# A change to a kernel

A Trainium2 kernel in raw Bass. Each change is traced through the code before it is run; then its result is given, and at the end why.

## The inputs

From the reference program:

~~~python
D_MODEL = 1024
BATCH = 1
SEQ = 1024
DEPTH = 1
CHUNK = 64
Q_BLOCK = 128
EPS = 1e-6
POOL_WIDTH = D_MODEL // 4
POOL_WINDOWS = (2, 4, 8, 16)
POOL_GROUPS = len(POOL_WINDOWS)
POOL_GROUP = POOL_WIDTH // POOL_GROUPS
GLA_WIDTH = D_MODEL // 4
GLA_HEADS = 4
GLA_HEAD_DIM = GLA_WIDTH // GLA_HEADS
GLA_GATE_RANK = 16
GLA_TAU = 16.0
FOX_WIDTH = D_MODEL - POOL_WIDTH - GLA_WIDTH
FOX_HEAD_DIM = 64
FOX_HEADS = FOX_WIDTH // FOX_HEAD_DIM
D_FF = ((-(-8 * D_MODEL // 3)) + 255) // 256 * 256
IN_SIZES = (POOL_WIDTH,
            GLA_WIDTH, GLA_WIDTH, GLA_WIDTH, GLA_WIDTH,
            GLA_GATE_RANK,
            FOX_WIDTH, FOX_WIDTH, FOX_WIDTH,
            FOX_HEADS)
IN_WIDTH = sum(IN_SIZES)
CTX_LEN = 256
GRID_W = 64
N_MIXERS = 3
N_ATTN = (DEPTH + 2) // N_MIXERS
N_FNET = (DEPTH + 1) // N_MIXERS
N_RWKV = DEPTH // N_MIXERS
NORM_EPS = 1e-6
DA_HEADS = 8
DA_HEAD_DIM = D_MODEL // DA_HEADS // 2
ROPE_BASE = 10000.0
SUBLN_EPS = 1e-5
FN_GROUPS = 8
def setup_inputs(seed=0):
    out = dict(first_inputs(seed))
    for name, value in second_inputs(seed + 1).items():
        if name != "x":
            out[name + "_2"] = value
    return out
def setup_inputs(seed=0):
    import zlib
    import numpy as np
    out = dict(_drawn_inputs(seed))
    spreads = {}
    factors = {'ln1': 3.414,
     'b_a': 3.943,
     'gla_gn': 8.0,
     'ln2': 4.226,
     'ln_f': 2.736,
     'ctx_2': 4.021,
     'c_ctx_2': 2.996,
     'norm_gain_2': 8.0,
     'ada_b_2': 3.912,
     'final_gain_2': 7.858,
     'da_lam_q_2': 8.0,
     'da_lam_k_2': 8.0,
     'da_subln_gain_2': 22.206}
    for name, (base, spread) in spreads.items():
        noise = np.random.default_rng([zlib.crc32(name.encode()), seed]).standard_normal(out[name].shape)
        drawn = base * np.exp(spread * noise) if base else spread * noise
        out[name] = jnp.asarray(drawn.astype(out[name].dtype))
    for name, factor in factors.items():
        out[name] = (out[name] * factor).astype(out[name].dtype)
    return out
~~~

## The kernel

This version passes the check below. Parts that the changes do not touch are left out, as marked.

~~~python
import math
from collections import namedtuple
from contextlib import ExitStack
import numpy as np
import concourse.bass as bass
from concourse import mybir
F32 = mybir.dt.float32
F32R = mybir.dt.float32r
U32 = mybir.dt.uint32
ACT = mybir.ActivationFunctionType
ALU = mybir.AluOpType
AX = mybir.AxisListType
P = 128
D = 1024
KT = D // P
SEQ = 1024
NT = SEQ // P
HALF = SEQ // 2
# ... lines 19 to 37 left out
class Steps:
    def __init__(self, eng, sem, per=0, i=0):
        self.eng, self.sem, self.base, self.n, self.per = eng, sem, i * per, 0, per
# ... lines 41 to 48 left out
class Core:
    def __init__(self, nc, ctx, dram):
        self.nc, self.ctx, self.d, self.sems = nc, ctx, dram, []
        self.hh_at = next_place(nc)
        self.hh = self.sb("h_hi", [P, KT, SEQ], F32R)
        self.hl_at = next_place(nc)
        self.hl = self.sb("h_lo", [P, KT, SEQ], F32R)
        self.wh_at = next_place(nc)
        self.wh = self.sb("w_hi", [P, 2, D], F32R)
        at = self.wl_at = nc.sbuf_base
        self.wl = self.sb("w_lo", [P, 2, D], F32R)
        assert nc.sbuf_base - at == 8 * D
        self.wraw = nc.alloc_sbuf_tensor_at("w_whole", [P, 2, D], F32, offset=at)
        self.cols = self.sb("cols_sb", [P, NCOLS], F32)
        self.ident = self.sb("ident", [P, P], F32)
        self.mods = self.sb("mods", [P, ADA_TILES, 2], F32)
        self.eps = self.sb("eps_col", [P, 2], F32)
        self.neglam = self.sb("neglam", [P, 1], F32)
        self.subg = self.sb("subg", [P, 1], F32)
        self.psum = ctx.enter_context(nc.psum_tensor("psum", [P, 8 * 512], F32))
        self.ps = [self.psum[:, i * 512:(i + 1) * 512] for i in range(8)]
    def sb(self, name, shape, dt):
        return self.ctx.enter_context(self.nc.sbuf_tensor(name, shape, dt))
    def sem(self, name):
        self.sems.append(self.nc.alloc_semaphore(name))
        return self.sems[-1]
# ... lines 75 to 78 left out
class Phase:
    def __init__(self, core, name):
        self.core, self.name, self.stack = core, name, ExitStack()
# ... lines 82 to 86 left out
    def sb(self, name, shape, dt):
        return self.stack.enter_context(self.core.nc.sbuf_tensor(f"{self.name}_{name}", shape, dt))
    def sem(self, name):
        return self.core.sem(f"{self.name}_{name}")
class Weights:
    def __init__(self, ph, core, bufs, last, pieces, raws=2):
        self.in_place = raws == 0
        self.raw = core.wraw if self.in_place else ph.sb("w_raw", [P, raws, D], F32)
        self.raw_of = [b % max(raws, 1) if raws else b for b in range(2)]
        self.core, self.bufs, self.last, self.pieces = core, bufs, last, pieces
        self.loaded = [ph.sem(f"w_loaded{b}") for b in range(2)]
        self.hi = [ph.sem(f"w_hi{b}") for b in range(2)]
        self.lo = [ph.sem(f"w_lo{b}") for b in range(2)]
        self.piece_done = ph.sem("piece_done")
        self.uses = [max(bufs.count(b), 1) for b in range(2)]
# ... lines 102 to 104 left out
    def load(self, sync, i, c, src):
        b = self.bufs[c]
        if self.in_place:
            self.wait_free(sync, i, c)
        elif self.raw.shape[1] == 2:
            sync.wait_ge(self.lo[b], self.nth(i, c) + 1)
        elif c:
            sync.wait_ge(self.lo[self.bufs[c - 1]], self.nth(i, c - 1) + 2)
        else:
            final = len(self.bufs) - 1
            before = self.bufs[final]
            sync.wait_ge(self.lo[before], self.nth(i, final) + 2 - self.uses[before])
        sync.dma_start(self.raw[:, self.raw_of[b], :], src).then_inc(self.loaded[b], 16)
    def wait_free(self, eng, i, c):
        b = self.bufs[c]
        before = [x for x in range(c) if self.bufs[x] == b]
# ... lines 121 to 125 left out
    def round_hi(self, act, i, c):
        b = self.bufs[c]
        act.wait_ge(self.loaded[b], self.nth(i, c) * 16 + 16)
        if not self.in_place:
            self.wait_free(act, i, c)
        act.activation(self.core.wh[:, b, :], self.raw[:, self.raw_of[b], :], ACT.Copy).then_inc(self.hi[b], 1)
# ... lines 132 to 134 left out
    def subtract_lo(self, pool, i, c):
        b = self.bufs[c]
        pool.wait_ge(self.hi[b], self.nth(i, c) + 1)
        pool.tensor_tensor(self.core.wl[:, b, :], self.raw[:, self.raw_of[b], :], self.core.wh[:, b, :].bitcast(F32),
                           ALU.subtract).then_inc(self.lo[b], 1)
    def start_pieces(self, pe):
        pe.sem_inc(self.piece_done, self.pieces)
    def wait_tile(self, pe, i, c):
        b = self.bufs[c]
        pe.wait_ge(self.lo[b], self.nth(i, c) + 2)
    def contract(self, pe, c, out, hi, lo, at, n, k):
        b = self.bufs[c]
        wh, wl = self.core.wh[:, b, k * P:(k + 1) * P], self.core.wl[:, b, k * P:(k + 1) * P]
        rh, rl = hi[:, k, at:at + n], lo[:, k, at:at + n]
        pe.matmul(out, wh, rh, start=(k == 0), stop=False)
        pe.matmul(out, wh, rl, start=False, stop=False)
        last = pe.matmul(out, wl, rh, start=False, stop=(k == KT - 1))
        if k == KT - 1:
            last.then_inc(self.piece_done, 1)
# ... lines 154 to 158 left out
class GatedScores:
    def __init__(self, ph):
        self.q_hi = ph.sb("q_hi_twice", [P, 2, SEQ], F32R)
        self.q_lo = ph.sb("q_lo_and_gates", [P, 2, SEQ], F32R)
        self.k = ph.sb("k_hi_lo", [P, 2, SEQ], F32R)
        self.k_hi = ph.sb("k_hi_and_gates", [P, 2, SEQ], F32R)
        self.rows = [slice(z * DH, (z + 1) * DH) for z in range(2)]
# ... lines 166 to 191 left out
class Transposes:
    def __init__(self, ph, core, y, hi, lo, groups, width, gain, bias=None, first_bank=0, slots=None, tmp=None):
        self.core, self.y, self.hi_t, self.lo_t = core, y, hi, lo
        self.groups, self.width, self.gain, self.bias = groups, width, gain, bias
        self.bank, self.slots = (lambda n: core.ps[first_bank + n % 4]), slots or groups * width
        self.ready = ph.sem("y_ready")
        self.turned = ph.sem("h_turned")
        self.hi = ph.sem("h_hi")
        self.lo = ph.sem("h_lo")
        self.tmp_done = ph.sem("h_tmp") if bias else None
        self.tmp = tmp if tmp is not None else ph.sb("h_tmp", [P, 2, width * P], F32) if bias else None
    def pe(self, pe, g, ks=range(KT)):
        if 0 in ks:
            pe.wait_ge(self.ready, g + 1)
# ... lines 206 to 220 left out
    def dve(self, dve, g, ks=range(KT)):
        w = self.width * P
        for k in ks:
            n = g * KT + k
            dve.wait_ge(self.hi, n + 1)
            src, hi, lo = self.bank(n)[:, 0:w], self.hi_t[:, k, g * w:(g + 1) * w], self.lo_t[:, k, g * w:(g + 1) * w]
            if self.bias:
# ... lines 228 to 232 left out
                dve.tensor_tensor(lo, self.tmp[:, n % 2, :], hi.bitcast(F32), ALU.subtract).then_inc(self.lo, 1)
            else:
                dve.scalar_tensor_tensor(lo, src, self.gain(k), hi.bitcast(F32), ALU.mult, ALU.subtract)\
                   .then_inc(self.lo, 1)
# ... lines 237 to 275 stand in the diff
    GATES = DH
    def gate_parts(self, b):
        w = self.core.wh[:, b, :].rearrange("p (k c) -> p k c", k=KT)
# ... lines 279 to 290 stand in the diff
    def contract_gates(self, pe, tile, out, at, k):
        w = self.core.wh[:, tile[0], k * P:(k + 1) * P]
        pe.matmul(out, w, self.core.hh[:, k, at:at + HALF], start=(k == 0), stop=False)
        last = pe.matmul(out, w, self.core.hl[:, k, at:at + HALF], start=False, stop=(k == KT - 1))
# ... lines 295 to 301 stand in the diff
        wh, wl = self.core.wh[:, b, k * P:(k + 1) * P], self.core.wl[:, b, k * P:(k + 1) * P]
        rh, rl = self.core.hh[:, k, at:at + HALF], self.core.hl[:, k, at:at + HALF]
        pe.matmul(out, wh, rh, start=(k == 0), stop=False)
        pe.matmul(out, wh, rl, start=False, stop=False)
        last = pe.matmul(out, wl, rh, start=False, stop=(k == KT - 1))
        if k == KT - 1:
            last.then_inc(self.piece_done, 1)
def mixers(core, mix, mix_at, gates):
# ... lines 310 to 315 stand in the diff
    units = [[(u // KT, u % KT) for u in range(sum(COUNT[:t]), sum(COUNT[:t + 1]))] for t in range(SLOTS)]
# ... lines 317 to 323 left out
    EARLY_BANK = (7, 5, 7, 1, 7, 1, 7, 1)
    HALVES = 2 * len(RowProjection.PARTLY)
# ... lines 326 to 329 left out
    with Phase(core, "fox") as ph, Phase(core, "gla") as pg, Phase(core, "gate") as pa, Phase(core, "in") as pi:
# ... lines 331 to 336 left out
        v_hi_part = lambda j: v_parts[:, 4 * j:4 * j + 4, 0:4:3, :]
        v_lo_part = lambda j: v_parts[:, 4 * j:4 * j + 4, 1:3, :]
        v_of = lambda h, kt: v[:, (2 * kt + h) * P:(2 * kt + h + 1) * P]
        st = ph.sb("next_qkv", [P, 3, SEQ], F32)
# ... lines 341 to 384 left out
        wa = st[0:16, 2, 0:2 * P]
        cst = st[:, 0, 0:P]
        lamr = st[:, 1, 0:4 * DH].rearrange("p (r c) -> p r c", c=DH)
        lam = st[:, 1, 4 * DH:4 * DH + 8]
        y = mix
        junk = (kd, qx)
        gates_hi = v[:, SEQ:2 * SEQ]
        key_rest, query_rest = la[:, 0, :], la[:, 1, :]
# ... lines 393 to 399 stand in the diff
        s_xp = [ph.sem(f"x_again{t}") for t in range(HALVES // 2)]
        s_early_lo, s_early_mm, s_early_sum, s_early_st = (ph.sem(n) for n in ("early_lo", "early_mm", "early_sum", "early_stored"))
        tr = Transposes(pi, core, y, core.hh, core.hl, 2, 4, lambda k: core.cols[:, C_LN1 + k:C_LN1 + k + 1])
# ... lines 403 to 419 left out
        s_om, s_oev, s_sm, s_rs, s_y = (pg.sem(n) for n in ("o_mm", "o_act", "squares_mm", "rstd", "y_step"))
# ... lines 421 to 439 left out
        with nc.Block() as block:
            @block.sync
            def _(sync):
# ... lines 443 to 458 left out
                for f in range(2, ws.FRONT):
                    ws.load(sync, ws.front(f), d["w_in"][ws.SOURCE[f], :, :])
                    if f == 6:
                        sync.wait_ge(s_f, 4)
                        for r in GATE_ROWS:
# ... lines 464 to 474 stand in the diff
                    sync.dma_start(x_plus[n], d["x"][t, :, :]).then_inc(s_xp[n], 16)
                sync.wait_ge(s["scored"], PAIRS * UNITS)
# ... lines 477 to 484 left out
            def _(pool):
# ... lines 486 to 499 left out
                def pooled(c):
# ... lines 501 to 503 left out
                    step(pool.tensor_tensor(u[:, c, :], dst[:, :], u[:, c, :], ALU.subtract))
                    pool.sem_inc(s_pooled, 1)
                def body(i, more):
                    for slot in range(SLOTS):
                        h, qb = slot // 16, slot % 16
# ... lines 509 to 515 stand in the diff
                            n = (qb + 1) * P
                            pool.wait_ge(s["recips"], i * UNITS + h * 8 + qb + 1)
# ... lines 518 to 537 left out
                pool.dma_start(core.ident[:, :], d["shape_consts"][:, K_ID:K_ID + P]).then_inc(s_first, 16)
                pool.dma_start(core.cols[:, :], d["cols"]).then_inc(s_first, 16)
# ... lines 540 to 543 left out
                pool.wait_ge(tr.ready, 1)
                ws.subtract_gates(pool, ws.front(0))
                pool.dma_start(lamr, d["lam_rows"].partition_broadcast(P)).then_inc(s_lam_rows, 16)
                ws.subtract_lo(pool, ws.front(1))
# ... lines 548 to 551 left out
                for f in range(2, ws.FRONT):
                    ws.subtract_lo(pool, ws.front(f))
                    if f == 4:
                        pool.wait_ge(s_la, 4)
# ... lines 556 to 562 stand in the diff
                def table_of_roots():
                    act.wait_ge(s_step, 1)
# ... lines 565 to 573 left out
                def copy(p):
                    act.wait_ge(ws.piece_done, p + 1)
# ... lines 576 to 586 left out
                def absolute():
                    for n in range(4):
                        act.wait_ge(s_lm, n + 1)
                        act.activation(ab[:, n // 2, half(n)], ps[n][:, :], ACT.Abs,
                                       bias=core.cols[:, C_BA + n // 2:C_BA + n // 2 + 1]).then_inc(s_abs, 1)
# ... lines 592 to 606 left out
                def exps(pr):
# ... lines 608 to 613 left out
                    if pr:
                        act.wait_ge(s_om, 2)
# ... lines 616 to 619 left out
                def output_copies(pr, n):
                    act.wait_ge(s_om, 2 * pr + n + 1)
# ... lines 622 to 638 left out
                def stage(n, p, bank=PIECE_BANK):
                    act.wait_ge(ws.piece_done, ws.done(n, p))
                    act.activation(st[:, p // 2, half(p)], ps[bank][:, :], ACT.Copy).then_inc(s["staged"], 1)
                def q_hi(n, z):
                    act.wait_ge(s["staged"], 6 * n + 2)
                    qk.round_own_q(act, st[:, 0, :], z, DH ** -0.5).then_inc(s["q_hi"], 1)
                def k_hi(n, z):
# ... lines 646 to 654 stand in the diff
                    n = (qb + 1) * P
                    act.wait_ge(s["maxed"], t + 1)
# ... lines 657 to 671 left out
                def pool_copy(m):
                    act.wait_ge(ws.piece_done, ws.pool_done(m))
                    act.activation(u[:, m // 2, half(m)], ps[PIECE_BANK][:, :], ACT.Copy).then_inc(s_u, 1)
                def pool_scale(m):
                    c = m // 2
                    act.wait_ge(s_pm, m + 1)
                    act.activation(mix[:, c, half(m)], ps[MIX_BANK[m]][:, :], ACT.Copy,
                                   scale=core.cols[:, C_POOL + c:C_POOL + c + 1]).then_inc(s_u, 1)
                def early_act(slot):
                    if slot in ROUND_SLOTS:
                        ws.round_hi(act, ws.behind(ROUND_SLOTS.index(slot)))
                    else:
                        k = RowProjection.EARLY[EARLY_HI.index(slot)]
                        act.wait_ge(ws.piece_done, ws.pool_done(3))
                        act.activation(core.hh[:, k, :], mix[:, k, :], ACT.Copy).then_inc(s["feat_hi"], 1)
                def body(i, more):
                    for slot in range(SLOTS):
# ... lines 689 to 715 left out
                            q_hi(i + 1, slot - 24)
                        if slot in (26, 27):
# ... lines 718 to 729 stand in the diff
                table_of_roots()
                square(0)
# ... lines 732 to 736 left out
                ws.round_hi(act, ws.front(1))
# ... lines 738 to 790 left out
                ws.round_hi(act, ws.pair(0, 2, first=True))
# ... lines 792 to 796 left out
                k_hi(0, 1)
# ... lines 798 to 806 stand in the diff
                first = Steps(dve, s_step)
                f = Steps(dve, s_f)
                step = Steps(dve, s_dve)
                gate = Steps(dve, s["gate_rows"])
# ... lines 811 to 829 left out
                def arguments(pr):
# ... lines 831 to 835 left out
                    dve.tensor_tensor(chunks(kd[:, :]), at(CHUNK - 1), chunks(bc), ALU.subtract).then_inc(s_arg, 1)
# ... lines 837 to 855 left out
                def states(pr):
# ... lines 857 to 859 left out
                    for n in range(NCH - 1):
                        if n % 8 == 0:
                            dve.wait_ge(s_kv, 4 * pr + n // 4 + 2)
                        bank, c0 = ps[2 * (n // 8) + n % 2], n % 8 // 2 * P
# ... lines 864 to 901 left out
                def gate_rows(i, h):
                    qk.gates_of_queries(dve, h, gates[:, :], sel[:, 2 * i + h, :]).then_inc(s["f_rows"], 1)
                def q_lo(n, z):
                    dve.wait_ge(s["q_hi"], 2 * n + z + 1)
                    qk.copy_q(dve, z)
                    qk.rest_own_q(dve, st[:, 0, :], z, DH ** -0.5).then_inc(s["q_done"], 1)
# ... lines 908 to 916 stand in the diff
                        dve.wait_ge(s_xp[a // 2], 16)
# ... lines 918 to 927 left out
                def turned(i, h, g, kt):
# ... lines 929 to 931 left out
                    dve.tensor_tensor(turned_lo(g, kt)[:, c0:HALF], turn_bank(g, kt)[:, c0:HALF],
                                      turned_hi(g, kt)[:, c0:HALF].bitcast(F32), ALU.subtract).then_inc(s["pt_lo"], 1)
# ... lines 934 to 940 left out
                def body(i, more):
                    for slot in range(SLOTS):
# ... lines 943 to 952 left out
                        if not more and slot in EARLY_LO:
# ... lines 954 to 956 left out
                            dve.tensor_tensor(core.hl[:, k, :], mix[:, k, :], core.hh[:, k, :].bitcast(F32), ALU.subtract)\
# ... lines 958 to 962 left out
                        if j >= 8:
                            for kt in second_turns[j]:
# ... lines 965 to 983 stand in the diff
                first(dve.memset(core.eps[:, 1:2], SUB_EPS))
# ... lines 985 to 995 left out
                normalise(3).then_inc(tr.ready, 1)
# ... lines 997 to 1003 left out
                normalise(7).then_inc(tr.ready, 1)
# ... lines 1005 to 1028 left out
                for pr in range(2):
                    dve.tensor_tensor(la[:, pr, :], la[:, pr, :], ab[:, pr, :], ALU.subtract).then_inc(s_la, 1)
# ... lines 1031 to 1047 left out
                    q_lo(0, z)
                dve.wait_ge(s_spread, 16 * len(GATE_ROWS))
# ... lines 1050 to 1061 stand in the diff
                pe.sem_inc(s["pt_turned"], 12)
                pe.sem_inc(s["pv_done"], 2)
                def project(a, b):
                    for unit in range(a, b):
                        p, k = unit // KT, unit % KT
                        f, n = ws.piece(p)
                        tile = ws.front(f) if p < ws.FRONT_PIECES else ws.pair(0, (p - ws.FRONT_PIECES) // 2, first=True)
                        if k == 0:
# ... lines 1070 to 1075 left out
                            elif p >= ws.FRONT_PIECES + 2:
                                pe.wait_ge(s["staged"], p - ws.FRONT_PIECES - 1)
# ... lines 1078 to 1125 left out
                def outputs(pr, hf):
# ... lines 1127 to 1130 left out
                    for t in range(4 * hf, 4 * hf + 4):
# ... lines 1132 to 1136 left out
                        for h in range(2):
                            r = slice(h * DH, (h + 1) * DH)
                            last = pe.matmul(out[r, :], vt[:, t, r], att[:, h, t, :], start=False, stop=True)
                    last.then_inc(s_om, 1)
                def sums_of_squares(pr):
                    for n in range(2):
                        pe.wait_ge(s_oev, 4 * pr + 2 * n + 2)
# ... lines 1144 to 1164 stand in the diff
                    pe.wait_ge(s_u, 4 + m)
                    pe.matmul(ps[MIX_BANK[m]][:, :], wp[:, m // 2, :], u[:, m // 2, half(m)], start=True, stop=True)\
                      .then_inc(s_pm, 1)
                def early_product(a, n):
# ... lines 1169 to 1178 left out
                    f, w = slice(t * P, (t + 1) * P), slice(c * HALF, (c + 1) * HALF)
                    out, wh, wl = ps[EARLY_BANK[a]][:, :], core.wh[:, n, w], core.wl[:, n, w]
                    pe.matmul(out, core.hh[:, k, f], wh, start=(n == 0), stop=False)
                    pe.matmul(out, core.hh[:, k, f], wl, start=False, stop=False)
                    last = pe.matmul(out, core.hl[:, k, f], wh, start=False, stop=(n == 1))
                    if n == 1:
                        last.then_inc(s_early_mm, 1)
# ... lines 1186 to 1205 stand in the diff
                        n = min(HALF, keys - a)
                        at = score_at(qb) + a
                        out = core.psum[:, at:at + n]
                        qk.multiply(pe, out, h, c0, slice(a, a + n), stop=(a + n < keys))
                    pe.matmul(core.psum[:, at + n - P:at + n], idr[:, :], ngr[:, :], start=False, stop=True)\
                      .then_inc(s["scored"], 1)
                def turn_blocks(i, h, g, kt, blocks):
                    for b in blocks:
                        last = pe.transpose(turn_bank(g, kt)[:, b * P:(b + 1) * P],
                                            block_of(4 * g + b)[:, kt * P:(kt + 1) * P], core.ident[:, :])
# ... lines 1216 to 1244 left out
                def body(i, more):
# ... lines 1246 to 1248 left out
                    for slot in range(SLOTS):
# ... lines 1250 to 1254 left out
                        if slot == 5:
                            pe.wait_ge(s["v_done"], 2 * i + 2)
# ... lines 1257 to 1289 left out
                            times_v(i, h, 1, j - 9)
                        if more:
# ... lines 1292 to 1306 stand in the diff
                for k in range(4):
# ... lines 1308 to 1338 left out
                outputs(1, 1)
# ... lines 1340 to 1347 stand in the diff
class RowProjection:
# ... lines 1349 to 1351 left out
    PARTLY = range(4, NT)
    def __init__(self, ph, core, feat, w_src, raw, wh, wl):
        self.core, self.feat, self.w_src, self.raw, self.wh, self.wl = core, feat, w_src, raw, wh, wl
        self.loaded = [ph.sem(f"row_loaded{k}") for k in range(KT)]
        self.fhi, self.flo, self.whi, self.wlo, self.wlo_dve = (
            ph.sem(n) for n in ("feat_hi", "feat_lo", "row_hi", "row_lo", "row_lo_dve"))
        self.early, self.mm, self.read = ph.sem("early_mm"), ph.sem("tile_mm"), ph.sem("tile_read")
    def sync(self, sync):
        for k in self.ORDER:
            if k in self.LOADED_BEFORE:
                sync.sem_inc(self.loaded[k], 16)
            else:
                sync.dma_start(self.raw[:, k, :], self.w_src[k, :, :]).then_inc(self.loaded[k], 16)
    def act(self, act):
        for k in self.ORDER:
            if k in self.LATE:
                act.activation(self.core.hh[:, k, :], self.feat[:, k, :], ACT.Copy).then_inc(self.fhi, 1)
            if k not in self.LOADED_BEFORE:
                act.wait_ge(self.loaded[k], 16)
            act.activation(self.wh[:, k, :], self.raw[:, k, :], ACT.Copy).then_inc(self.whi, 1)
# ... lines 1372 to 1374 left out
    def pool(self, pool):
        for k in self.ON_POOL:
            self.row_rest(pool, k).then_inc(self.wlo, 1)
    def dve(self, dve):
        def feature(k):
            dve.tensor_tensor(self.core.hl[:, k, :], self.feat[:, k, :], self.core.hh[:, k, :].bitcast(F32),
                              ALU.subtract).then_inc(self.flo, 1)
# ... lines 1382 to 1424 left out
class ModulatedTurn:
    ON_ACT = (1, 3, 6)
    def __init__(self, ph, core, rows, hi, lo, tmp, gain, bias):
        self.core, self.rows, self.hi_t, self.lo_t, self.tmp, self.gain, self.bias = core, rows, hi, lo, tmp, gain, bias
        self.ready, self.turned, self.hi, self.lo, self.whole_act, self.whole_dve = (
            ph.sem(n) for n in ("t_ready", "t_turned", "t_hi", "t_lo", "t_whole_act", "t_whole_dve"))
    def bank(self, n):
        return self.core.ps[n % 4][:, :]
    def pe(self, pe, g, k):
        n = g * KT + k
        if k == 0:
            pe.wait_ge(self.ready, g + 1)
# ... lines 1437 to 1466 left out
class QuadrantProducts:
# ... lines 1468 to 1470 left out
    FIRST = ("p1", "p6", "p5", "p7")
# ... lines 1472 to 1475 left out
    def __init__(self, ph, core, place, mix_at, hid_dram):
        self.core, self.hid_dram = core, hid_dram
        at = core.wh_at
# ... lines 1479 to 1495 left out
        S = {q: (place(f"gu_{n}_hi", [P, 4, HALF], mix_at + (32 + 16 * j) * 1024, F32R),
                 place(f"gu_{n}_lo", [P, 4, HALF], mix_at + (40 + 16 * j) * 1024, F32R))
             for j, (n, q) in enumerate((("s1", "p5"), ("s2", "p6"), ("s4", "p3")))}
# ... lines 1499 to 1502 left out
        self.a.update(p1=quadrant(0, 0), p2=quadrant(0, 1), p4=quadrant(1, 1), p7=quadrant(1, 0))
# ... lines 1504 to 1513 left out
    def load(self, sync, i):
        if not (isinstance(i, int) and i == 1):
            sync.wait_ge(self.s["lo"], self.nth(i - 1, "p3"))
        for c in range(2):
            sync.dma_start(self.raw[:, c, :], self.core.d["w_gu"][2 * i + c, :, :]).then_inc(self.s["loaded"], 16)
# ... lines 1519 to 1552 left out
        src = self.plain[q] if q in self.plain else self.t_raw[q][:, :]
# ... lines 1554 to 1556 left out
        pool.tensor_tensor(self.w_lo[q][:, :], src, self.w_hi[q][:, :].bitcast(F32), ALU.subtract).then_inc(self.s["lo"], 1)
# ... lines 1558 to 1560 left out
        first = isinstance(i, int) and i == 1
# ... lines 1562 to 1574 left out
        (ah, al), wh, wl = self.a[q], self.w_hi[q], self.w_lo[q]
# ... lines 1576 to 1625 left out
def second_half(core, ph, pg, pd, mix, mix_at, hid, hid_at):
    nc, d, ps = core.nc, core.d, core.ps
# ... lines 1628 to 1669 left out
    ws = Weights(pg, core, [0, 1], [1, 3], 4, raws=0)
    hid_dram = nc.dram_tensor("kept_hid", (FT, P, SEQ), F32, kind="Internal").ap()
# ... lines 1672 to 1681 left out
        pg.sem(f"ctx_{n}") for n in ("loaded", "squares_and_root", "means_and_rows", "turned", "hi", "whole_and_lo", "kept",
                                     "again"))
# ... lines 1684 to 1687 left out
    loaded = [pd.sem(f"w_loaded{b}") for b in range(2)]
# ... lines 1689 to 1691 left out
        pd.sem(n) for n in ("row", "added", "squares", "means", "roots", "inverse"))
# ... lines 1693 to 1702 left out
        first = len(stages) if g else 1
# ... lines 1704 to 1725 left out
        def tile(i, last=False):
# ... lines 1727 to 1850 left out
    def weights(g, first, last, b):
        wh, wl = (last_wh, last_wl) if g and last else (first_wh, first_wl) if first and not g else (core.wh, core.wl)
# ... lines 1853 to 2041 left out
        def rest(g, n, b, last=False):
# ... lines 2043 to 2160 left out
        first, second = range(0, 4), range(4, KT)
# ... lines 2162 to 2261 left out
class FullScores:
    def __init__(self, keys, place):
        self.q_hi = place("q_hi_twice", [P, 2, SEQ], 69, F32R)
        self.q_lo = place("q_lo_twice", [P, 2, SEQ], 77, F32R)
        self.k = place("k_hi_lo", [P, 2, keys], 85, F32R)
        self.rows = [slice(z * DH, (z + 1) * DH) for z in range(2)]
# ... lines 2268 to 2287 left out
class HeadWeights:
    BUF = {"q": 0, "k": 1, "z": 0, "v": 1}
    SOURCE = {"q": 0, "k": 1, "v": 2, "z": 3}
    PIECES, FIRST = 10, 3
    def __init__(self, ph, core):
        self.core = core
        self.loaded = [ph.sem(f"w_loaded{b}") for b in range(2)]
        self.hi = [ph.sem(f"w_hi{b}") for b in range(2)]
        self.lo = [ph.sem(f"w_lo{b}") for b in range(2)]
        self.piece_done = ph.sem("piece_done")
# ... lines 2298 to 2301 left out
    def v_done(self, h, j):
        return h * self.PIECES + j + 1
    def load(self, sync, h, c, src, before):
        if before is not None:
            sync.wait_ge(self.piece_done, before)
        b = self.BUF[c]
        sync.dma_start(self.core.wraw[:, b, :], src).then_inc(self.loaded[b], 16)
    def round_hi(self, act, h, c):
        b = self.BUF[c]
        act.wait_ge(self.loaded[b], self.nth(h, c) * 16 + 16)
        act.activation(self.core.wh[:, b, :], self.core.wraw[:, b, :], ACT.Copy).then_inc(self.hi[b], 1)
    def subtract_lo(self, pool, h, c):
        b = self.BUF[c]
        pool.wait_ge(self.hi[b], self.nth(h, c) + 1)
        pool.tensor_tensor(self.core.wl[:, b, :], self.core.wraw[:, b, :], self.core.wh[:, b, :].bitcast(F32),
                           ALU.subtract).then_inc(self.lo[b], 1)
    def wait_tile(self, pe, h, c):
        b = self.BUF[c]
        pe.wait_ge(self.lo[b], self.nth(h, c) + 1)
    def contract(self, pe, c, out, hi, lo, at, n, k, own=None):
        b = self.BUF[c]
        wh, wl = own or (self.core.wh[:, b, :], self.core.wl[:, b, :])
        wh, wl = wh[:, k * P:(k + 1) * P], wl[:, k * P:(k + 1) * P]
        rh, rl = hi[:, k, at:at + n], lo[:, k, at:at + n]
        pe.matmul(out, wh, rh, start=(k == 0), stop=False)
        pe.matmul(out, wh, rl, start=False, stop=False)
        last = pe.matmul(out, wl, rh, start=False, stop=(k == KT - 1))
        if k == KT - 1:
            last.then_inc(self.piece_done, 1)
def differential_attention(core, ph, mix_at, lead):
    nc, d, ps, hc = core.nc, core.d, core.ps, lead.hc
# ... lines 2333 to 2338 left out
    TURN_BANK, O_BANK, SS_BANK, VT_BANK = (7, 6, 5), (0, 3), (4, 7), (4, 2, 6)
# ... lines 2340 to 2356 left out
    if True:
# ... lines 2358 to 2377 left out
        first_raw = {c: place(f"first_{c}_whole", [P, D], 16 + 8 * m + 4) for m, c in enumerate("kz")}
        ws = HeadWeights(ph, core)
# ... lines 2380 to 2388 left out
        for k, at in OUT_AT.items():
# ... lines 2390 to 2399 left out
        OUT_BANKS = ((1, 1), (0, 4), (5, 1), (3, 4))
# ... lines 2401 to 2407 left out
        FIRST = {"q0": ("q", 0, 4), "v0": ("v", 0, 5), "k0": ("k", 0, 6), "vc": ("v", CONTEXT, 7), "kc": ("k", CONTEXT, 4),
# ... lines 2409 to 2413 left out
        def first_bank(name):
            c, part, bank = FIRST[name]
# ... lines 2416 to 2434 left out
        with nc.Block() as block:
            @block.sync
            def _(sync):
                lead.sync(sync)
                sync.sem_inc(s["o_stored"], 16)
                def load(h, c, before):
                    ws.load(sync, h, c, d["da_w_in"][4 * h + ws.SOURCE[c], :, :], before)
# ... lines 2442 to 2531 left out
            def _(pool):
# ... lines 2533 to 2597 left out
            def _(act):
# ... lines 2599 to 2621 left out
                def v_hi(h, j, banks=VT_BANK):
                    at, n = VT[j]
                    act.wait_ge(s["v_turned"], 3 * h + j + 1)
                    act.activation(v[0][:, at:at + n, :], ps[banks[j]][:, 0:n * P].rearrange("p (t m) -> p t m", t=n),
                                   ACT.Copy).then_inc(s["v_hi"], 1)
# ... lines 2627 to 2753 left out
                def first_split(name):
                    c, part, _ = FIRST[name]
# ... lines 2756 to 2823 left out
            def _(dve):
# ... lines 2825 to 2850 left out
                def v_lo(h, j, banks=VT_BANK):
                    at, n = VT[j]
                    dve.wait_ge(s["v_hi"], 3 * h + j + 1)
                    dve.tensor_tensor(v[1][:, at:at + n, :], ps[banks[j]][:, 0:n * P].rearrange("p (t m) -> p t m", t=n),
                                      v[0][:, at:at + n, :].bitcast(F32), ALU.subtract).then_inc(s["v_done"], 1)
# ... lines 2856 to 2952 left out
                def first_rest(name):
                    c, part, _ = FIRST[name]
# ... lines 2955 to 3010 left out
                def out_banks(t):
                    bank, step = OUT_BANKS[t % 4]
# ... lines 3013 to 3045 left out
            def _(pe):
# ... lines 3047 to 3080 left out
                def turn_v(h, j, banks=VT_BANK):
                    at, n = VT[j]
                    pe.wait_ge(s["v_copied"], 3 * h + 3)
                    for t in range(n):
                        last = pe.transpose(ps[banks[j]][:, t * P:(t + 1) * P], vT[:, (at + t) * P:(at + t + 1) * P],
                                            core.ident[:, :])
                    last.then_inc(s["v_turned"], 1)
# ... lines 3088 to 3164 left out
                def out_products(t, k, cs=range(2)):
                    bank, step = OUT_BANKS[t % 4]
# ... lines 3167 to 3205 left out
                def first(name, ks=range(KT), split=False):
                    c, part, _ = FIRST[name]
# ... lines 3208 to 3259 left out
def program(nc, d):
    with ExitStack() as ctx:
        core = Core(nc, ctx, d)
        with ExitStack() as first:
            mix_at = next_place(nc)
            d["x_plus"] = nc.dram_tensor("kept_x_plus", (NT, P, D), F32, kind="Internal").ap()
            mix = first.enter_context(nc.sbuf_tensor("mix", [P, KT, SEQ], F32))
            core.next_rows = nc.alloc_sbuf_tensor_at("wo_w_whole", [P, KT, D], F32, offset=next_place(nc))
            with ExitStack() as rows:
                gate_rows = rows.enter_context(nc.sbuf_tensor("gate_rows", [P, SEQ], F32))
# ... lines 3270 to 3314 left out
    a["w_in"] = feature_tiles(np.concatenate(order, axis=1))
# ... lines 3316 to 3356 left out
~~~

## The check

Each version is built for the chip and then run in the instruction-level simulator with its race detector on. The run must end, and the outputs must be finite and agree with the reference within bounds. A version can fail by a data race, a semaphore race, a deadlock, NaN or inf, wrong values, a read of memory that it has not written, or a refusal by the build. The simulator fills memory that was never written with NaN and refuses most reads of bytes that still belong to an earlier tile. The race detector takes semaphore waits and drains, with what follows from them, as order. Queue order serves between TensorE's matmuls and transposes, except in the row-tile case below; on another engine it does not order a compute instruction's write after an earlier compute instruction's read, whatever the distance. It also counts as data races, when nothing orders them, two engines on one PSUM bank and 32-partition quadrant, reads included; two matmuls from different row tiles of one tiling mode into one bank and quadrant; and two Pool instructions in which different Q7 cores both read or both write the same 16 partitions, the cores being counted from each operand's start partition. A wait on an engine's compute instruction covers its earlier compute instructions. Most reads of SBUF or PSUM bytes last written under another tensor's name are refused, padding included.

## Change 1, to the kernel above

~~~diff
--- before.py
+++ after.py
@@ -237,39 +237,60 @@
 class MixerWeights:
     FRONT, FRONT_PIECES, PAIR_PIECES = 9, 18, 6
     SOURCE = (0, 3, 4, 5, 6, 7, 8, 9, 10)
-    def __init__(self, ph, core):
+    def __init__(self, ph, core, first_raw):
         self.core = core
         self.loaded = [ph.sem(f"w_loaded{b}") for b in range(2)]
         self.hi = [ph.sem(f"w_hi{b}") for b in range(2)]
         self.lo = [ph.sem(f"w_lo{b}") for b in range(2)]
         self.piece_done = ph.sem("piece_done")
+        self.first_raw = first_raw
+        self.first_loaded, self.half_hi, self.half_lo = (ph.sem(n) for n in ("w_first_loaded", "w_half_hi", "w_half_lo"))
     FRONT_ORDER = ((0, 0), (1, 0), (0, 1), (1, 1))
     def piece(self, p):
         return self.FRONT_ORDER[p] if p < 4 else (p // 2, p % 2)
     def front(self, f):
-        return (f + 1) % 2, f // 2, 3 if f == 2 else max(2 * f - 2, 0)
+        return (f + 1) % 2, f // 2, 3 if f == 2 else max(2 * f - 2, 0), f // 2
     def pair(self, i, c, first=False):
         b, use = ((0, i * 2 + 4), (1, i + 5), (0, i * 2 + 5))[c]
-        return b, use, (16, 18, 20)[c] if first else i * 6 + (18, 16, 20)[c]
+        return b, use, (16, 18, 20)[c] if first else i * 6 + (18, 16, 20)[c], (4, i + 5, i + 5)[c]
     def pool(self, j):
-        return (self.pair(4, 0), (1, 9, 40))[j]
+        return (self.pair(4, 0), (1, 9, 40, 9))[j]
     def behind(self, j):
-        return ((0, 13, self.pool_done(1)), (1, 10, self.pool_done(3)))[j]
+        return ((0, 13, self.pool_done(1), 9), (1, 10, self.pool_done(3), 10))[j]
     def done(self, i, p):
         return i * self.PAIR_PIECES + self.FRONT_PIECES + p + 1
     def pool_done(self, m):
         return 4 * self.PAIR_PIECES + self.FRONT_PIECES + m + 1
     def load(self, sync, tile, src):
-        b, use, free = tile
+        b, use, free, _ = tile
         if not (isinstance(free, int) and free == 0):
             sync.wait_ge(self.piece_done, free)
         sync.dma_start(self.core.wraw[:, b, :], src).then_inc(self.loaded[b], 16)
+    HALVES = (slice(0, HALF), slice(HALF, D))
+    def load_first(self, sync, n, src):
+        sync.wait_ge(self.lo[0], 2 * n + 3)
+        sync.dma_start(self.first_raw, src).then_inc(self.first_loaded, 16)
+    def round_halves(self, act, n):
+        b, use, free, _ = self.pair(n, 0)
+        act.wait_ge(self.first_loaded, n * 16)
+        act.wait_ge(self.piece_done, free)
+        for cols, signal in zip(self.HALVES, (self.half_hi, self.hi[b])):
+            act.activation(self.core.wh[:, b, cols], self.first_raw[:, cols], ACT.Copy).then_inc(signal, 1)
+    def subtract_halves(self, pool, n):
+        b, use = self.pair(n, 0)[:2]
+        for cols, ready, count, signal in zip(self.HALVES, (self.half_hi, self.hi[b]), (n, use + 1),
+                                              (self.half_lo, self.lo[b])):
+            pool.wait_ge(ready, count)
+            pool.tensor_tensor(self.core.wl[:, b, cols], self.first_raw[:, cols],
+                               self.core.wh[:, b, cols].bitcast(F32), ALU.subtract).then_inc(signal, 1)
+    def wait_half(self, pe, n):
+        pe.wait_ge(self.half_lo, n)
     def round_hi(self, act, tile):
-        b, use, _ = tile
-        act.wait_ge(self.loaded[b], use * 16 + 16)
+        b, use = tile[:2]
+        act.wait_ge(self.loaded[b], tile[3] * 16 + 16)
         act.activation(self.core.wh[:, b, :], self.core.wraw[:, b, :], ACT.Copy).then_inc(self.hi[b], 1)
     def subtract_lo(self, pool, tile):
-        b, use, _ = tile
+        b, use = tile[:2]
         pool.wait_ge(self.hi[b], use + 1)
         pool.tensor_tensor(self.core.wl[:, b, :], self.core.wraw[:, b, :], self.core.wh[:, b, :].bitcast(F32),
                            ALU.subtract).then_inc(self.lo[b], 1)
@@ -279,12 +300,12 @@
         raw = self.core.wraw[:, b, :].rearrange("p (k c) -> p k c", k=KT)
         return w[:, :, 0:self.GATES], w[:, :, self.GATES:P], raw[:, :, 0:self.GATES]
     def round_gates(self, act, tile):
-        b, use, _ = tile
+        b, use = tile[:2]
         hi, _, raw = self.gate_parts(b)
         act.wait_ge(self.loaded[b], use * 16 + 16)
         act.activation(hi, raw, ACT.Copy).then_inc(self.hi[b], 1)
     def subtract_gates(self, pool, tile):
-        b, use, _ = tile
+        b, use = tile[:2]
         hi, lo, raw = self.gate_parts(b)
         pool.wait_ge(self.hi[b], use + 1)
         pool.tensor_tensor(lo, raw, hi.bitcast(F32), ALU.subtract).then_inc(self.lo[b], 1)
@@ -295,7 +316,7 @@
         if k == KT - 1:
             last.then_inc(self.piece_done, 1)
     def wait_tile(self, pe, tile):
-        b, use, _ = tile
+        b, use = tile[:2]
         pe.wait_ge(self.lo[b], use + 1)
     def contract(self, pe, tile, out, at, k):
         b = tile[0]
@@ -310,6 +331,7 @@
     nc, d, ps = core.nc, core.d, core.ps
     PAIRS, UNITS = 4, 16
     SLOTS, PIECE_BANK, O_BANK, FIRST_BANKS = 32, 7, 6, (6, 7)
+    V_BANKS, FIRST_V_BANKS = (7, 3), (6, 3)
     COUNT = [0, 0, 0, 3, 5, 1, 1, 1, 5, 1, 1, 1, 1, 1, 1, 2, 1, 1, 1, 1, 4, 1, 1, 1, 5, 2, 2, 2, 2, 0, 0, 0]
     FIRST_IN_SLOT = {4: 5, 5: 1, 6: 1, 7: 1, 8: 2}
     assert len(COUNT) == SLOTS and sum(COUNT) == 6 * KT
@@ -393,7 +415,7 @@
         u = mix
         pool_bufs = (st[:, 0, :], st[:, 1, :])
         chunks = lambda ap: ap.rearrange("p (n c) -> p n c", c=CHUNK)
-        ws = MixerWeights(ph, core)
+        ws = MixerWeights(ph, core, mix[:, 0, :])
         x_plus = [over(f"wo_x_plus{k}_{n}", [P, SEQ], at + 4 * SEQ * k)[:, :] for k in (0, 1)
                   for n, at in (("a", core.hh_at), ("b", core.hl_at))]
         x_half = lambda a: x_plus[a // 2][:, half(a)]
@@ -464,11 +486,15 @@
                             sync.dma_start(gates[r:r + 8, :], fl[32:40, 0, :]).then_inc(s_spread, 16)
                 for c in range(3):
                     ws.load(sync, ws.pair(0, c, first=True), d["w_in"][11 + c, :, :])
+                sync.wait_ge(s_om, 4)
                 with sync.Fori(0, PAIRS - 1) as i:
                     for c in range(3):
-                        ws.load(sync, ws.pair(i + 1, c), d["w_in"][14 + 3 * i + c, :, :])
-                for j in (1, 0):
-                    ws.load(sync, ws.pool(j), d["w_in"][1 + j, :, :])
+                        if c == 0:
+                            ws.load_first(sync, i + 1, d["w_in"][14 + 3 * i, :, :])
+                        else:
+                            ws.load(sync, ws.pair(i + 1, c), d["w_in"][14 + 3 * i + c, :, :])
+                ws.load(sync, ws.pool(1), d["w_in"][2, :, :])
+                ws.load_first(sync, PAIRS, d["w_in"][1, :, :])
                 for j in range(2):
                     ws.load(sync, ws.behind(j), d["w_o"][RowProjection.EARLY[j], :, :])
                 for n, t in enumerate(RowProjection.PARTLY):
@@ -509,7 +535,7 @@
                         if more and slot in (3, 11):
                             ws.subtract_lo(pool, ws.pair(i + 1, (0, 3, 11).index(slot)))
                         if more and slot == 30:
-                            ws.subtract_lo(pool, ws.pair(i + 2, 0))
+                            ws.subtract_halves(pool, i + 2)
                         if not more and slot == 2:
                             ws.subtract_lo(pool, ws.pool(1))
                         if qb < 8:
@@ -556,7 +582,7 @@
                         pool.memset(att[:, :, :, :], 0.0).then_inc(s_att0, 1)
                 for c in range(3):
                     ws.subtract_lo(pool, ws.pair(0, c, first=True))
-                ws.subtract_lo(pool, ws.pair(1, 0))
+                ws.subtract_halves(pool, 1)
                 pairs(pool, body)
             @block.scalar
             def _(act):
@@ -646,9 +672,9 @@
                     act.wait_ge(s["staged"], 6 * n + 4)
                     qk.round_own_k(act, st[:, 1, :], z).then_inc(s["k_hi"], 1)
                     qk.round_second_k(act, st[:, 1, :], z).then_inc(s["k_copied"], 1)
-                def v_hi(n, j):
+                def v_hi(n, j, bank):
                     act.wait_ge(s["v_turned"], 2 * n + j + 1)
-                    act.activation(v_hi_part(j), ps[PIECE_BANK][:, :].rearrange("p (t h m) -> p t h m", t=4, h=2),
+                    act.activation(v_hi_part(j), ps[bank][:, :].rearrange("p (t h m) -> p t h m", t=4, h=2),
                                    ACT.Copy).then_inc(s["v_hi"], 1)
                 def probs(i, h, qb):
                     t = i * UNITS + h * 8 + qb
@@ -718,12 +744,11 @@
                             k_hi(i + 1, slot - 26)
                         if slot == 30:
                             act.wait_ge(s["pv_done"], nth_pt(i, 1, 1, 3) + 3)
-                            v_hi(i + 1, 0)
+                            v_hi(i + 1, 0, V_BANKS[0])
                     if more:
-                        ws.round_hi(act, ws.pair(i + 2, 0))
-                    if more:
+                        ws.round_halves(act, i + 2)
                         act.wait_ge(s["pv_done"], nth_pt(i, 1, 1, 7) + 3)
-                        v_hi(i + 1, 1)
+                        v_hi(i + 1, 1, V_BANKS[1])
                     else:
                         pool_scale(POOL_SCALE.index(SLOTS))
                 act.sem_inc(s["probs"], 2)
@@ -798,9 +823,9 @@
                 rstd(1)
                 stage(0, 4, FIRST_BANKS[0])
                 stage(0, 5, FIRST_BANKS[1])
-                v_hi(0, 0)
-                v_hi(0, 1)
-                ws.round_hi(act, ws.pair(1, 0))
+                ws.round_halves(act, 1)
+                v_hi(0, 0, FIRST_V_BANKS[0])
+                v_hi(0, 1, FIRST_V_BANKS[1])
                 pairs(act, body)
             @block.vector
             def _(dve):
@@ -908,9 +933,9 @@
                 def k_lo(n, z):
                     dve.wait_ge(s["k_hi"], 2 * n + z + 1)
                     qk.rest_own_k(dve, st[:, 1, :], z).then_inc(s["k_done"], 1)
-                def v_lo(n, j):
+                def v_lo(n, j, bank):
                     dve.wait_ge(s["v_hi"], 2 * n + j + 1)
-                    dve.tensor_tensor(v_lo_part(j), ps[PIECE_BANK][:, :].rearrange("p (t h m) -> p t h m", t=4, h=2),
+                    dve.tensor_tensor(v_lo_part(j), ps[bank][:, :].rearrange("p (t h m) -> p t h m", t=4, h=2),
                                       v_hi_part(j).bitcast(F32), ALU.subtract).then_inc(s["v_done"], 1)
                 def early_sums(slot):
                     for a in early_ends.get(slot, ()):
@@ -965,19 +990,21 @@
                                 turned(i, h, 1, kt)
                         if not more and j > 8:
                             early_sums(slot)
+                        if slot == 10:
+                            gate_rows(i, 1)
                         if not more:
                             continue
-                        if j == 13:
-                            gate_rows(i + 1, h)
+                        if slot == 13:
+                            gate_rows(i + 1, 0)
                         if slot in (24, 25):
                             q_lo(i + 1, slot - 24)
                         if slot in (26, 27):
                             k_lo(i + 1, slot - 26)
                         if slot == 30:
-                            v_lo(i + 1, 0)
+                            v_lo(i + 1, 0, V_BANKS[0])
+                    if more:
+                        v_lo(i + 1, 1, V_BANKS[1])
                     output(i, 1, 1)
-                    if more:
-                        v_lo(i + 1, 1)
                 dve.sem_inc(s["pt_lo"], 2)
                 dve.sem_inc(s["o_read"], 1)
                 dve.memset(core.eps[:, 0:1], EPS)
@@ -1050,12 +1077,11 @@
                 gate_terms()
                 dve.wait_ge(s_sel, 16 * len(GATE_ROWS))
                 gate_rows(0, 0)
-                gate_rows(0, 1)
                 for z in range(2):
                     k_lo(0, z)
                 gated(1)
                 for j in range(2):
-                    v_lo(0, j)
+                    v_lo(0, j, FIRST_V_BANKS[j])
                 pairs(dve, body)
             @block.tensor
             def _(pe):
@@ -1144,21 +1170,29 @@
                         pe.matmul(ps[4 + n][:, :], blk[:, :], sq[:, half(n)], start=True, stop=True).then_inc(s_sm, 1)
                 def contract(n, p, k):
                     if k == 0:
-                        if p % 2 == 0:
+                        if p == 0:
+                            ws.wait_half(pe, n)
+                        elif p % 2 == 0:
                             ws.wait_tile(pe, ws.pair(n, p // 2))
                         if p:
                             pe.wait_ge(s["staged"], 6 * n + p)
                         else:
                             pe.wait_ge(s["v_done"], 2 * n)
+                    if p == 0 and k == KT // 2:
+                        ws.wait_tile(pe, ws.pair(n, 0))
                     ws.contract(pe, ws.pair(n, p // 2), ps[PIECE_BANK][:, :], (p % 2) * HALF, k)
                 def contract_pool(m, k):
                     if k == 0:
-                        if m % 2 == 0:
-                            ws.wait_tile(pe, ws.pool(m // 2))
+                        if m == 0:
+                            ws.wait_half(pe, PAIRS)
+                        elif m == 2:
+                            ws.wait_tile(pe, ws.pool(1))
                         if m:
                             pe.wait_ge(s_u, m)
                         else:
                             pe.wait_ge(s["v_done"], 2 * PAIRS)
+                    if m == 0 and k == KT // 2:
+                        ws.wait_tile(pe, ws.pool(0))
                     ws.contract(pe, ws.pool(m // 2), ps[PIECE_BANK][:, :], (m % 2) * HALF, k)
                 def mix_pool(m):
                     pe.wait_ge(s_pooled, m // 2 + 1)
@@ -1186,20 +1220,19 @@
                 def early_products(slot, a=0, z=None):
                     for unit in early_units.get(slot, ())[a:z]:
                         early_product(*unit)
-                def turn_v(n, j):
-                    if j == 0:
-                        pe.wait_ge(s["staged"], 6 * n + 6)
-                    else:
-                        pe.wait_ge(s["v_done"], 2 * n + 1)
+                def turn_v(n, j, bank, staged=6):
+                    pe.wait_ge(s["staged"], 6 * n + staged)
                     for t in range(4):
                         at = (4 * j + t) * P
-                        last = pe.transpose(ps[PIECE_BANK][:, t * P:(t + 1) * P], st[:, 2, at:at + P], core.ident[:, :])
+                        last = pe.transpose(ps[bank][:, t * P:(t + 1) * P], st[:, 2, at:at + P], core.ident[:, :])
                     last.then_inc(s["v_turned"], 1)
                 def score(i, h, qb):
                     pe.wait_ge(s["probs"], i * UNITS + h * 8 + qb + (-1 if qb in (2, 3) else 1))
                     if qb == 0:
                         pe.wait_ge(s["pt_lo"], nth_pt(i, h, 0, 0) + 1)
                         pe.wait_ge(s["f_rows"], 2 * i + h + 1)
+                    if h == 0 and qb == 3:
+                        pe.wait_ge(s["v_done"], 2 * i + 2)
                     c0 = slice(qb * P, (qb + 1) * P)
                     keys = (qb + 1) * P
                     for a in range(0, keys, HALF):
@@ -1292,15 +1325,15 @@
                             for p, k in units[slot][FIRST_IN_SLOT.get(j, 0) + (j == 8):]:
                                 contract(i + 1, p, k)
                             if slot == 29:
-                                turn_v(i + 1, 0)
+                                turn_v(i + 1, 0, V_BANKS[0])
+                            if slot == 31:
+                                turn_v(i + 1, 1, V_BANKS[1])
                         else:
                             if j > 8:
                                 early_products(slot)
                             if slot in POOL_MIX:
                                 mix_pool(POOL_MIX.index(slot))
                     times_v(i, 1, 1, 7)
-                    if more:
-                        turn_v(i + 1, 1)
                 pe.wait_ge(s_first, 32)
                 pe.wait_ge(s_rows_pool, 2)
                 tr.pe(pe, 0, range(0, 4))
@@ -1340,8 +1373,8 @@
                 project(166, 173)
                 sums_of_squares(1)
                 project(173, 192)
-                turn_v(0, 0)
-                turn_v(0, 1)
+                turn_v(0, 0, FIRST_V_BANKS[0], 5)
+                turn_v(0, 1, FIRST_V_BANKS[1])
                 pe.wait_ge(s["consts_r"], 1)
                 pe.wait_ge(s_rs, 6)
                 pairs(pe, body)
~~~

### Trace

1. The hunks in order.
 - MixerWeights: new `first_raw` (`mix[:, 0, :]`), semaphores `w_first_loaded`, `w_half_hi`, `w_half_lo`. Tiles get a fourth entry, the load count.
 - New `load_first`, `round_halves`, `subtract_halves`, `wait_half`. `round_hi` waits on `tile[3]`; unpackings shortened.
 - mixers: `V_BANKS = (7, 3)`, `FIRST_V_BANKS = (6, 3)`.
 - sync: `wait_ge(s_om, 4)`, then `load_first` for c == 0; pool loads become `load(pool(1))`, `load_first(PAIRS)`.
 - Pool: `subtract_halves` at slot 30 and before `pairs`.
 - ACT: `v_hi` takes a bank; `round_halves` replaces `round_hi`; before `pairs` it comes ahead of `v_hi`.
 - DVE: `v_lo` takes a bank; `gate_rows` moves to slots 10 and 13; `v_lo(i+1, 1)` comes before `output(i, 1, 1)`.
 - PE: half waits in `contract` and `contract_pool`; `turn_v` loses its `v_done` wait, moves to slot 31; `score` waits on `v_done` at h == 0, qb == 3.

2. Load counts. `loaded[0]` takes front tiles with b == 0: f = 1, 3, 5, 7, uses 0..3, so `f // 2` = 0..3. `loaded[1]` takes f = 0, 2, 4, 6, 8, uses 0..4. Then `pair(0, 0)`: b 0, use 4, fourth entry 4. `pair(0, 2)`: use 5, entry 5. `pair(1, 0)` has use 6 but goes to `first_loaded`. `pair(1, 2)`: use 7, entry 6. `pair(3, 2)`: use 11, entry 8. `pool(0)` = `pair(4, 0)`, use 12, separate. `behind(0)`: use 13, entry 9. On buffer 0: 4 front, `pair(0, 0)`, and `pair(0..3, 2)` at 5..8, then 9. This agrees. Buffer 1: `pair(i, 1)` entry i + 5 = 5..8, `pool(1)` 9, `behind(1)` 10. `round_gates` keeps `use * 16 + 16` for f = 0, use 0. Counts close.

3. Half counts. `round_halves(1)` waits `first_loaded` 16, `piece_done` = 6 + 18 = 24, that is all six pieces of pair 0 plus the 18 front ones. `half_hi` becomes 1, `hi[0]` becomes 7 = use + 1. Pool waits `half_hi` 1, then `hi[0]` 7; `half_lo` 1, `lo[0]` 7. For n = 4: `piece_done` 42 = 18 + 24; `lo[0]` 13. `load_first(1)` needs `lo[0]` >= 5: does that free the buffer? `lo[0]` of 5 is `pair(0, 0)`, which does not use `first_raw`. For n = 2, 2 * 2 + 3 = 7: `pair(1, 0)` second half done, so `first_raw` was read by Pool; ACT's reads finished before `hi[0]`. n = 4 needs 11: `lo[0]` after `pair(3, 0)`, use 10. Correct.

4. Does `mix[:, 0, :]` serve as a raw buffer while other things use it? `y = mix` and `u = mix`. At the start `y` holds normalised rows; the gated half writes its outputs into some mix rows (`output_copies` and a step `s_y`). `sync.wait_ge(s_om, 4)` waits for all four `outputs`. The last `outputs(1, 1)` is issued on PE after both pairs. Which mix rows the gated stage then reads and writes is left out, but pools use `u[:, 0..1, :]` (`pool_copy` writes `u[:, m // 2]`), and those are mix rows 0 and 1. Gated outputs therefore belong to rows 2 and 3, Fox outputs to 4 to 7. PE consumption of the early `y` happens far before `s_om` 4. Other overlays on row 0 lie in lines left out; the author's choice of `s_om` 4 points at one last reader in the gated products, consistent with scratch there. Row 0 is read under the name `mix`, by a DMA written under `mix`.

5. End of row 0's life. `pool_copy(0)` and `pool_copy(1)` write `u[:, 0, :]`, while `first_raw` still holds `pool(0)` weights until Pool's subtract. `pool_copy(0)` waits `piece_done` >= `pool_done(0)` = 24 + 18 + 0 + 1 = 43. That piece's k == 4 unit waits `lo[0]` >= 13, the second half subtraction. So the write by ACT follows Pool's reads, through PE. Ordered.

6. First half sufficiency. `contract(n, 0, k)` for k 0..3 reads columns 0..511 of `wh` and `wl`: `HALVES[0]`, matched by `half_lo` n. At k == 4 `lo[0]` is awaited before issue. Is `wl[0]` free when Pool writes? `round_halves` waited `piece_done` free before `half_hi`, Pool waits on that. Good. Is `half_hi` at count n ambiguous? One increment per n; equal. The `wait_half(PAIRS)` in the pool case: `half_lo` 4, from slot 30 at i + 2 = 4, i = 2. Body trips with `more` run i = 0..2, giving n = 2, 3, 4. Complete.

7. ACT order for `pair(i + 2, 0)`: after slot 31, waits `piece_done` 18 + 6(i + 2). For i = 0 that is 30: all pieces of pair 1, projected by PE within slots 3..28 of trip 0. Pool at slot 30 waits `half_hi`, posted after ACT's slot 31. Pool's slots 30 and 31: does ACT slot 31 need Pool's? The former code had the same shape, one `hi[0]` wait in that position, fed by `round_hi` after slot 31. The new form adds `first_loaded`, fed by sync. Sync order: `load_first(i + 1)`, then `load(pair(i + 1, 1))`, `load(pair(i + 1, 2))`. `load_first(2)` waits `lo[0]` 7, from the prologue; `load(pair(1, 2))` before it needs `piece_done` 6 + 20 = 26, in trip 0. `pair(1, 1)` needs 22. No cycle. Prologue: `load_first(1)` needs `s_om` 4 and `lo[0]` 5; neither needs it.

8. Prologue `round_halves(1)` sits on ACT before `v_hi(0, 0)`. It waits `piece_done` 24, from `project(173, 192)`, and PE issues `turn_v` after. `turn_v(0, 0)` with staged 5 waits piece 4 staged, writing bank 6; it transposes `st[:, 2, 0:512]`, written by stage 4, half 0. `turn_v(0, 1)` waits staged 6. Bank 6 was `FIRST_BANKS[0]`, read by stage 4: ordered by staged 5. Bank 3 was a gated bank: `outputs` or `states` use it, and its last ACT/DVE readers come before DVE's `v_lo` but after what on PE? Stage 5 (ACT) follows `rstd(1)`; `ps[3]` as a kv bank (`2 * (n // 8) + n % 2`) was read by `states` before `outputs`. PE's order against them is through `outputs`, which needs states. Output banks themselves are left out.

9. Steady state, bank 3. `turn_v(i + 1, 1, 3)` at slot 31 waits only `staged` 6(i + 1) + 6. Bank 3 at that time: which scores or probabilities use it? Scores write `score_at(qb)`, left out; turn banks also left out. Pair trip's last score is qb 7 of h = 1 at slot 23: `h, qb = slot // 16, slot % 16`, qb < 8, so scores of h = 1 are at slots 16..23, and qb 8..15 are turns and products. ACT's last probs reading of h = 1 precedes its `pv_done` waits at slot 30. PE turns blocks at j > 8 only after probs are done, so the score banks have been read by then. If bank 3 is a score bank, its DVE max and ACT exp reads precede `turn_blocks`.

10. Reuse after slot 31: the next trip's `score(i + 1, 0, qb)` writes bank 3 unless ordered behind `v_hi` and `v_lo` of j = 1. The added line `if h == 0 and qb == 3: pe.wait_ge(s["v_done"], 2 * i + 2)` covers qb >= 3. At trip i + 1 it is 2(i + 1) + 2, exactly the count after `v_lo(i + 1, 1)`. So bank 3 is first met at qb 3; earlier blocks are of 128, 256 and 384 keys, and the -1 in `(2, 3)` hints at their own banks. Is the wait met? `v_lo` now comes before DVE's `output(i, 1, 1)`, after `v_hi` on ACT, which waits `pv_done` `nth_pt(i, 1, 1, 7) + 3`. PE issues `times_v(i, 1, 1, 7)` at trip end, before the next scores. No cycle.

11. `v` overwrite. `v_hi_part(1)` covers key tiles 4..7, read by `times_v` up to kt 7; ACT waits `pv_done` for that. `v_lo` follows `v_hi`, also after it. `st[:, 2]` is rewritten in the next trip by stage(·, 4), whose piece is contracted late, and `contract` p 0 waits `v_done` 2n, so the transposes are over. Bank 7 for p 0 in trip i + 1 is after `v_lo(i + 1, 0)` by the same wait.

12. `gate_rows`. `gate_rows(i, 1)` at slot 10 rewrites query gate rows for h = 1. Its `f_rows` count is 2i + 2; score h = 1 waits 2i + 2. Does PE still read head 1's rows of trip i - 1? Those scores ended in the previous trip, and DVE at slot 10 is past maxima of trip i. `gate_rows(i + 1, 0)` at slot 13 gives 2i + 3, after head 0's scores (slots 0..7) whose `scored` DVE awaited. Prologue gives 1; order 1, 2, 3 holds. `sel` column 2i + 1 stays in range. It runs in the last trip too, since it is before `continue`. Closed.

13. Forecast. No fault followed from a printed line. The riskiest new access is the DMA into `mix[:, 0, :]`, ordered by `wait_ge(s_om, 4)` at one end and `lo[0]` counts with `pool_done(0)` at the other; next is bank 3, closed by the `v_done` wait at qb 3. Left-out overlays on row 0 and bank 3's earlier readers in the prologue leave some risk of a data race. The version is expected to pass.

Verdict before the run: it passes the check (chance of passing: 70 in 100).

### Result

The version failed with a data race.

~~~text
RaceCondition: Single-core race (core 0)
WRITE(fox_v_hi_lo) without proper synchronization with prior op READ(fox_v_hi_lo) which is DVE instruction #181, but this WRITE is only synchronized with DVE instructions through #172.
Prior Instruction I-1513 : DVE TensorScalarPtr out=[dt.float32@gate_rows_set:[[1024, 128], [1, 1024]]] in=[dt.float32@fox_v_hi_lo_set+1024:[[2048, 128], [1, 1024]], dt.float32@fox_gate_parts_set:[[6, 128], [1, 1]], dt.float32@gla_log_decay_58_set+1024:[[2048, 128], [1, 1024]]] op0=AluOpType.mult reverse0=False op1=AluOpType.add reverse1=False apply_transpose=False is_tensor_scalar_addr=False is_scalar_tensor_tensor=True is_tensor_tensor_scan=False negate_second_output=False  update:S[fox_gate_rows]++1
Current Instruction I-683 : ACT Activation wait:S[fox_v_turned]>=2 out=[dt.float32r@fox_v_hi_lo_set+1024:[[2048, 128], [256, 4], [192, 2], [1, 64]]] in=[dt.float32@psum_set+1536:[[4096, 128], [1, 512]], 0, 1, 0] func=ActivationFunctionType.Copy  update:S[fox_v_hi]++1
~~~

## Trying a fix

The message names DVE instruction #181, which reads `fox_v_hi_lo` from element 1024 and posts `gate_rows`. The later write is ACT's `v_hi(0, 1)`: it waits `v_turned` 2, reads PSUM offset 1536 (bank 3) and is ordered only behind DVE #172. `gates_hi = v[:, SEQ:2 * SEQ]` shares elements within 1024 to 2047 with `v_hi_part(1)`; the reader likely sits in `gate_terms()`. Formerly `turn_v(0, 1)` waited `v_done` 1, posted by `v_lo(0, 0)` after that read. The new `turn_v` dropped this wait with the shared bank. Step 11 weighed only `times_v` readers. The prologue must regain the DVE order; a wait on PE also orders bank 3's DVE readers. Later trips print no gate read of `v`, and their `v_hi` waits `pv_done`.

~~~diff
--- before.py
+++ after.py
@@ -1375,4 +1375,5 @@
                 project(173, 192)
                 turn_v(0, 0, FIRST_V_BANKS[0], 5)
+                pe.wait_ge(s["v_done"], 1)
                 turn_v(0, 1, FIRST_V_BANKS[1])
                 pe.wait_ge(s["consts_r"], 1)
~~~

`v_done` 1 follows the gate read in DVE's order, and `v_turned` 2 carries that order to ACT's write. The wait closes no cycle: `v_lo(0, 0)` needs `v_hi(0, 0)`, whose `round_halves(1)` needs `s_om` 4, `lo[0]` 5 and `piece_done` 24, none behind the second turn. Counts and space are unchanged. A second race may remain at bank 3 in later trips or at row 0 of `mix`, since left-out lines decide both. Chance of passing: 77 in 100.

The patched version passed the check.

The pass confirms that the order restored in the prologue removes the reported race; the patched version was not run on a chip. The patch cures the fault but adds more order than the reported pair needs: the second transposes, which write bank 3, wait for `v_lo(0, 0)` again, so in the prologue they no longer overlap the first `v_hi` and `v_lo`. A wait on ACT before `v_hi(0, 1)`, for a DVE signal after the gate read, would order the reported pair and leave those transposes free. Whether bank 3's earlier readers in the prologue would then still be ordered rests on lines left out.

## Why change 1 failed

The rule is that a write to bytes which another engine reads earlier must be ordered after that read, by a wait or a drain, directly or through other engines; by the check, a wait on an engine's compute instruction covers its earlier compute instructions. Before the change the wait for `v_done` in `turn_v` gave that order, meant for the shared bank.

On a chip the values could come out wrong: the Trainium skill's architecture page calls unsynchronised concurrent access to the same memory a real hazard, and early V data would corrupt the gate rows. Not run on a chip.

The trace in hindsight. Step 8 went wrong. It walked `turn_v(0, 0)` and `turn_v(0, 1)` and checked banks 6 and 3 and `st[:, 2, 0:512]`, but never asked what else the removed `v_done` wait had ordered. It followed the source of the transposes and not the destination of the `v_hi` behind them. Step 11 did check overwriting of `v`, yet only against `times_v` in the steady state; it did not ask what `v` holds in the prologue.

Step 8 also left bank 3's prologue readers unresolved, and step 4 assigned gated and Fox rows of `mix` by inference; the patched version showed no fault at either. The forecast did name a possible data race, but at row 0 and bank 3, and the message puts the race on neither: bank 3 is only the source that the writer reads. Step 13's "No fault followed from a printed line" stopped short: the alias, the deleted wait and the order of `gate_terms()` and `v_lo` are printed and give the ordering to test, though the line that reads `gates_hi` is left out and only the message shows it. Its expectation that the version would pass was wrong.

To carry over. When a change removes a wait, for whatever reason, list every access which that wait ordered, directly or transitively, including those through aliases of a later write's destination, such as `gates_hi` inside `v`, and see that something else still orders each one that needs it.
